# A change to a kernel

A Trainium2 kernel in Tile. Each change is traced through the code before it is run; then its result is given, and at the end why.

## The inputs

From the reference program:

~~~python
D_MODEL = 2048
BATCH = 1
SEQ = 512
DEPTH = 1
GRID_W = 64
CTX_LEN = 256
EPS = 1e-6
N_MOD = 6
RW_HEAD_DIM = 64
RW_WIDTH = D_MODEL // 2
RW_HEADS = RW_WIDTH // RW_HEAD_DIM
DECAY_LORA = 64
AAA_LORA = 64
GATE_LORA = 160
LNX_EPS = 64e-5
RW_STATE_COLS = 2 * RW_WIDTH + 2 * DECAY_LORA + 2 * AAA_LORA
RW_COLS = RW_STATE_COLS + RW_WIDTH + GATE_LORA
RET_WIDTH = D_MODEL - RW_WIDTH
RET_HEADS = 8
RET_HEAD_DIM = RET_WIDTH // RET_HEADS
RET_CHUNK = 128
ROPE_BASE = 10000.0
RET_STATE_COLS = 2 * RET_WIDTH
RET_COLS = 4 * RET_WIDTH
P_IN = RW_COLS + RET_COLS
D_MIX = RW_WIDTH + RET_WIDTH
D_FF = 5632
kernel_name = 'hybrid_rwkv7_retention_convglu_dit'
_first_inputs = setup_inputs
~~~

The reference program's inputs, by name, type and shape:

~~~text
x: float32 [1, 512, 2048]
c: float32 [1, 2048]
ctx: float32 [1, 256, 2048]
c_ctx: float32 [2048]
w_ada: float32 [1, 2048, 12288]
b_ada: float32 [1, 12288]
norm_pre_mix: float32 [1, 2048]
norm_post_mix: float32 [1, 2048]
norm_pre_ffn: float32 [1, 2048]
norm_post_ffn: float32 [1, 2048]
w_in: float32 [1, 2048, 7584]
rw_conv: float32 [1, 3, 3488]
rw_w0: float32 [1, 2, 1024]
rw_w_up: float32 [1, 2, 64, 1024]
rw_a0: float32 [1, 2, 1024]
rw_a_up: float32 [1, 2, 64, 1024]
rw_g_up: float32 [1, 160, 1024]
rw_k_k: float32 [1, 1024]
rw_k_a: float32 [1, 1024]
rw_r_k: float32 [1, 16, 64]
rw_lnx_w: float32 [1, 1024]
rw_lnx_b: float32 [1, 1024]
w_out: float32 [1, 2048, 2048]
ffn_w_gate: float32 [1, 2048, 5632]
ffn_w_up: float32 [1, 2048, 5632]
ffn_conv: float32 [1, 3, 3, 5632]
ffn_conv_b: float32 [1, 5632]
ffn_w_down: float32 [1, 5632, 2048]
~~~

## The kernel

This version passes the check below. Parts that the changes do not touch are left out, as marked.

~~~python
import math
from contextlib import ExitStack
from itertools import chain
import numpy as np
import concourse.bass as bass
from concourse import mybir
F32 = mybir.dt.float32
F32R = mybir.dt.float32r
AF = mybir.ActivationFunctionType
ALU = mybir.AluOpType
PSUM = bass.MemoryType.PSUM
DRAM = bass.MemoryType.DRAM
D = 2048
KT = D // 128
L = 512
LC = 256
NP = 8
NH = 8
NF = 44
NQ = 4
FQ = NF // NQ
CDEC = math.exp(-0.5)
T_WD, T_AD, T_K, T_V, T_R, T_G0, T_RK, T_RV, T_RQ, T_RG = 16, 17, 0, 8, 18, 26, 27, 35, 43, 51
PK_K, PK_A, PR_K, PLNW, PLNB, PW0, PA0, PNPRE, PNPOST, PFPRE, PFPOST, PCONV, PFCB, PFCW, PBADA = range(15)
PLEN = [NP, NP, NP, NP, NP, 2 * NP, 2 * NP, KT, KT, KT, KT, 28 * 3, NF, NF * 9, 96]
POFF = np.concatenate([[0], np.cumsum(PLEN)]).tolist()
NPAR = POFF[-1]
TILES = [0,0,6,6,6,6,7,7,6,6,4]
SRAW = 8
SW = 2
SPART = 9
SADA = 5
LOOK = 2
CTILES = 13
SPANS = [88.8, 103.4, 45.0, 45.0, 90.0, 14.0, 28.0, 12.0]
G1 = 1
ADAW = 5
ADA = 10
EV = 4
ORDER = ((False, 0), (True, 2), (True, 3), (True, 0), (True, 1), (False, 1), (False, 2), (False, 3))
LAG = 8
BACK = 1
Y = dict(p0=2, p1=1, d0=4, d1=1, d2=2, b=1, s0=1, s1=6, s2=2, s3=2, c0=1, c1=1, c2=1.5, c3=1.5, o1=1, o2=4)
HEADS = [2,2]
class Obj:
    pass
def flat(ap):
    return ap.rearrange("p s t -> p (s t)")
def pull(steps, n=None):
    while n is None or n > 0:
        if next(steps, None) is None:
            return
        n = n and n - 1
def drain(steps):
    for _ in steps:
        pass
def merge(streams):
    at = [0.0] * len(streams)
    left = list(range(len(streams)))
    while left:
        i = min(left, key=lambda j: at[j])
        t = next(streams[i][0], None)
        if t is None:
            left.remove(i)
        else:
            at[i] += t / streams[i][1]
            if i == 0:
                yield t
class Kernel:
    def __init__(self, tc, a, out):
        self.tc, self.nc, self.a, self.out = tc, tc.nc, a, out
        self.es = ExitStack()
    def pool(self, es, name, bufs=1, **kw):
        return es.enter_context(self.tc.tile_pool(name=name, bufs=bufs, **kw))
    def bank(self):
        return self.ps_rw.tile([128, 512], F32, name="bank")
    def gbank(self):
        return self.ps_g.tile([128, 512], F32, name="gbank")
    def obank(self):
        return self.ps_out.tile([128, 512], F32, name="obank")
    def cbank(self):
        return self.ps_c.tile([128, 512], F32, name="bank")
    def t2(self):
        return self.work.tile([128, 520], F32, name="t2", bufs=self.nt2)
    def o2(self):
        return self.work.tile([128, 512], F32, name="o2", bufs=2)
    def t4(self):
        return self.work.tile([128, 1024], F32, name="t4", bufs=2)
    def t1(self):
        return self.work.tile([128, 256], F32, name="t1", bufs=2)
    def sv(self):
        return self.work.tile([128, 2, 2, 128], F32, name="sv", bufs=3)
    def w(self):
        return self.work.tile([128, 256], F32, name="w", bufs=self.nw)
    def part(self, src, pool, bufs, rawp=None):
        nc, w = self.nc, SW if rawp else self.wk
        n, m = src.shape[1:]
        raw = (rawp or self.wp).tile([128, w, 128], F32, name="raw", bufs=SRAW if rawp else self.rbufs)
        nc.sync.dma_start(raw[:, 0:n, 0:m], src)
        hi = pool.tile([128, w, 128], F32R, name="whi", bufs=bufs)
        lo = pool.tile([128, w, 128], F32R, name="wlo", bufs=bufs)
        nc.scalar.copy(hi[:, 0:n, 0:m], raw[:, 0:n, 0:m])
        nc.vector.tensor_tensor(lo[:, 0:n, 0:m], raw[:, 0:n, 0:m], hi[:, 0:n, 0:m].bitcast(F32), op=ALU.subtract)
        return hi[:, :, 0:m], lo[:, :, 0:m]
    def weights(self, src, nk, pool=None):
        for k0 in range(0, nk, self.wk):
            n = min(self.wk, nk - k0)
            hi, lo = self.part(src[:, k0:k0 + n], pool or self.wp, self.wbufs)
            for k in range(n):
                yield k0 + k, hi[:, k], lo[:, k]
    def gemm(self, src, nk, xh, xl):
        m = src.shape[2]
        ps = self.gbank()
        n = xh(0).shape[1]
        o = ps[0:m, 0:n]
        for k, hi, lo in self.weights(src, nk):
            self.nc.tensor.matmul(o, hi, xh(k), start=(k == 0), stop=False)
            self.nc.tensor.matmul(o, hi, xl(k), start=False, stop=False)
            self.nc.tensor.matmul(o, lo, xh(k), start=False, stop=(k == nk - 1))
        return o
    def stream(self, srcs):
# ... lines 122 to 124 left out
        def load():
            src = next(blocks, None)
            if src is not None:
                n, m = src.shape[1:]
                raw = self.wp.tile([128, w, 128], F32, name="raw", bufs=self.rbufs)
                nc.sync.dma_start(raw[:, 0:n, 0:m], src)
                raws.append((raw, n, m))
        def cut():
            if raws:
                raw, n, m = raws.pop(0)
                hi = self.wp.tile([128, w, 128], F32R, name="whi", bufs=self.wbufs)
                lo = self.wp.tile([128, w, 128], F32R, name="wlo", bufs=self.wbufs)
                nc.scalar.copy(hi[:, 0:n, 0:m], raw[:, 0:n, 0:m])
                nc.vector.tensor_tensor(lo[:, 0:n, 0:m], raw[:, 0:n, 0:m], hi[:, 0:n, 0:m].bitcast(F32), op=ALU.subtract)
                parts.append((hi, lo, n, m))
                load()
# ... lines 141 to 144 left out
        while parts:
            hi, lo, n, m = parts.pop(0)
            for k in range(n):
                if k == 1:
                    cut()
                yield hi[:, k, 0:m], lo[:, k, 0:m]
    def split(self, src, hi, lo, bias=None):
        nc = self.nc
        if bias is None:
            nc.scalar.copy(hi, src)
            nc.vector.tensor_tensor(lo, src, hi.bitcast(F32), op=ALU.subtract)
        else:
            nc.scalar.activation(hi, src, AF.Identity, bias=bias)
            nc.vector.scalar_tensor_tensor(lo, src, bias, hi.bitcast(F32), op0=ALU.add, op1=ALU.subtract)
    def par(self, i, n=None):
        return self.prm[:, POFF[i]:POFF[i + 1]]
    def run(self):
        with ExitStack() as es:
            self.cp = self.pool(es, "const")
            self.dr = self.pool(es, "dram", space=DRAM)
            with ExitStack() as esw, ExitStack() as es1, ExitStack() as esx:
# ... lines 166 to 174 left out
                self.lo = [[kc.tile([128, LC], F32, name=f"{c}c") for c in ("tw", "ta")],
                           [self.keep.tile([128, 2, L], F32R, name=c) for c in ("tw", "ta")]]
# ... lines 177 to 199 left out
    def mixers(self, es, esw, esx, esc, whole):
        self.lp = None
        self.work, self.nt2 = self.pool(esc, "work_ctx", reuse_waits="tile"), 7
        self.nw = 2
        self.bw = self.pool(esc, "batch_ctx", reuse_waits="tile")
        nc_ = NP // 2
        ctx, tiles = self.ctx_tiles, self.lat_tiles
        steps = [lambda b=b: self.context(b) for b in range(nc_)] + [lambda p=p: self.latent(p) for p in range(NP)]
        ctx = ctx[2:]
        esa, ada = ExitStack(), iter(())
        B = steps[0]()
        drain(self.rw_prep(B))
        for i, n in enumerate(TILES):
# ... lines 213 to 224 left out
            elif not last:
                B = steps[i + 1]()
# ... lines 227 to 241 left out
            if i == nc_ - 1:
                esc.close()
                P = self.pool(es, "gate", reuse_waits="tile")
                self.sg0 = [P.tile([128, L], F32R, name=f"sg0{c}") for c in "hl"]
                self.sg1 = P.tile([96, L], F32R, name="sg1")
                self.work, self.nt2 = self.pool(es, "work", reuse_waits="tile"), 8
                self.nw = 3
                bw = self.bw = self.pool(es, "batch0", reuse_waits="tile")
                B = steps[nc_]()
                for t in self.rw_prep(B):
# ... lines 252 to 262 left out
        with ExitStack() as es1:
            bws = [bw, self.pool(es1, "batch1", side="right", reuse_waits="tile")]
            self.rp = self.pool(es1, "ret", side="right", reuse_waits="tile")
            self.lp = self.rp
            self.rope, heads = None, 0
            left = NP - px
            for i in range(left):
                old = B
                streams = [(chain(self.rw_chain(old), self.rw_out(old)), SPANS[3])]
                if i + 1 < left:
                    self.bw = bws[(i + 1) % 2]
                    B = self.latent(px + i + 1)
# ... lines 275 to 280 left out
        with ExitStack() as es1:
# ... lines 282 to 285 left out
            self.oh = [self.fp.tile([128, L], F32R, name=f"hh{k}") for k in range(KT)]
            self.ol = [self.fp.tile([128, L], F32R, name=f"hl{k}") for k in range(KT)]
            def back():
                for k in range(NP + heads):
                    t = self.rp.tile([128, L], F32, name="om", bufs=4)
                    self.nc.sync.dma_start(t, self.o_mix[k])
                    self.split(t, self.oh[k], self.ol[k])
                    yield 1
            todo = [self.retention(h, 1) for h in range(heads, NH)]
            drain(merge([(chain.from_iterable(todo[0::2]), 1), (chain([LAG], chain.from_iterable(todo[1::2])), 1), (back(), BACK)]))
    def const(self, name, pool=None, dtype=F32):
        src = self.a[name]
        t = (pool or self.cp).tile(list(src.shape), dtype, name="c_" + name)
        self.nc.sync.dma_start(t, src)
        return t
    def setup(self):
# ... lines 302 to 306 left out
        self.ones = self.cp.tile([128, 128], F32, name="ones")
        nc.vector.memset(self.ones, 1.0)
        self.eps = self.cp.tile([128, 1], F32, name="eps")
        nc.vector.memset(self.eps, 1e-6)
        self.sc = self.cp.tile([128, KT, 2], F32, name="sc")
        nc.scalar.activation(self.sc, self.cc, AF.Silu)
        self.s1 = self.cp.tile([128, KT, 2], F32, name="s1")
        self.sh1 = self.cp.tile([128, KT, 2], F32, name="sh1")
        self.mod = self.cp.tile([128, 4, KT], F32, name="mod")
        self.conv_w = self.par(PCONV).rearrange("p (t w) -> p t w", w=3)
        self.states = self.dr.tile([NP, 64, 2, 128], F32, name="states")
        self.kv_c = self.dr.tile([2, NP, 128, LC], F32, name="kv_c")
        self.kvr = self.dr.tile([3, NP, 128, L], F32, name="kvr")
        self.ret_s = self.dr.tile([NH, 128, 2, 128], F32, name="ret_s")
        self.ret_t = self.dr.tile([4, NH, 128, L], F32, name="ret_t")
        self.o_mix = self.dr.tile([KT, 128, L], F32, name="o_mix")
    def rw_setup(self):
# ... lines 324 to 331 left out
        self.kah = P.tile([128, NP], F32, name="kah")
        self.kam = P.tile([128, NP], F32, name="kam")
        self.w0h = P.tile([128, 2, NP], F32, name="w0h")
        self.a0h = P.tile([128, 2, NP], F32, name="a0h")
# ... lines 336 to 339 left out
        self.eps12 = P.tile([128, 1], F32, name="eps12")
        nc.vector.memset(self.eps12, 1e-12)
        self.epslnx = P.tile([128, 1], F32, name="epslnx")
        nc.vector.memset(self.epslnx, 64e-5)
    def ada_block(self, pool, src, tag="ada", bufs=3):
        nc = self.nc
        ps = self.bank()
        for k0 in range(0, KT, 4):
            w = pool.tile([128, 4, 256], F32, name=tag, bufs=bufs)
# ... lines 349 to 353 left out
        t = pool.tile([128, 256], F32, name=tag + "_t", bufs=2)
# ... lines 355 to 359 left out
    def rstd(self, pool, ss, n, width, name):
        nc = self.nc
        r = pool.tile([128, n], F32, name=name)
        nc.scalar.activation(r, ss, AF.Sqrt, scale=1.0 / width, bias=self.eps)
        nc.vector.reciprocal(r, r)
        return r
    def start(self):
        nc, a, sp = self.nc, self.a, self.sp
        self.scw = sp.tile([128, KT, 32], F32, name="scw")
# ... lines 369 to 371 left out
        xs, rs, last = [[], []], [], [None, None]
        accs = [sp.tile([128, n], F32, name=f"acc{n}") for _, _, n, _ in kinds]
        for k in range(KT):
            for i, (pool, name, n, tag) in enumerate(kinds):
                t = pool.tile([128, n], F32, name=f"{tag}r{k}", tag=f"{tag}{k}")
                nc.sync.dma_start(t, a[name][:, k])
                sq = sp.tile([128, n], F32, name=f"sq{n}", bufs=2) if k else accs[i]
# ... lines 379 to 394 left out
        tiles = (T_WD, T_AD, T_K, T_V)
# ... lines 396 to 398 left out
        def mod(k):
            pt = blocks[k] if k < LOOK else self.ada_block(sp, a["ada1"][k], bufs=SADA)
            nc.vector.tensor_scalar(self.sh1[:, k], pt[:, 0:2], b[:, 0, k:k + 1], None, op0=ALU.add)
            t = sp.tile([128, 2], F32, name="sc1", bufs=2)
            nc.vector.tensor_scalar(t, pt[:, 2:4], b[:, 1, k:k + 1], 1.0, op0=ALU.add, op1=ALU.add)
            nc.vector.tensor_scalar(self.s1[:, k], t, npre[:, k:k + 1], None, op0=ALU.mult)
            for i, (pool, n, c, his, los) in enumerate(((self.xc, LC, "c", self.xch, self.xcl), (self.xp, L, "x", self.xh, self.xl))):
                y = sp.tile([128, L], F32, name="y", bufs=2)[:, 0:n]
                nc.vector.scalar_tensor_tensor(y, xs[i][k], self.s1[:, k, 1 - i:2 - i], rs[i], op0=ALU.mult, op1=ALU.mult)
                his.append(pool.tile([128, n], F32R, name=f"{c}h{k}"))
                los.append(pool.tile([128, n], F32R, name=f"{c}l{k}", tag=f"{c}l{k}"))
                self.split(y, his[k], los[k], bias=self.sh1[:, k, 1 - i:2 - i])
# ... lines 411 to 427 left out
        def out(ctx, i):
            if i < 2:
                self.lora(ctx, i, pc[0][:, LC * i:LC * i + LC] if ctx else pl[i])
            else:
                self.rw_store(ctx, i - 2, 0, pc[1][:, LC * (i - 2):LC * (i - 2) + LC] if ctx else pl[i])
        kv = chain.from_iterable(f() for _, f in self.ctx_tiles[:2])
        for ctx, i in ORDER:
# ... lines 435 to 438 left out
    def proj(self, ctx):
        xh, xl = (self.xch, self.xcl) if ctx else (self.xh, self.xl)
        ps = self.gbank()
        for k in range(KT):
            hi, lo = next(self.wst)
            o = ps[0:hi.shape[1], 0:xh[0].shape[1]]
            self.nc.tensor.matmul(o, hi, xh[k], start=(k == 0), stop=False)
            self.nc.tensor.matmul(o, hi, xl[k], start=False, stop=False)
            self.nc.tensor.matmul(o, lo, xh[k], start=False, stop=(k == KT - 1))
            if k < KT - 1:
                yield
        return o
    def win(self, tile):
        return self.a["w_g1"] if tile is None else self.a["w_in"][tile]
    def conv3(self, ps, out, ci):
        nc = self.nc
        m, n = out.shape
        w = self.conv_w[0:m, ci]
        nc.scalar.activation(out, ps, AF.Copy, scale=w[:, 1:2])
        nc.vector.scalar_tensor_tensor(out[:, 1:n], ps[:, 0:n - 1], w[:, 0:1], out[:, 1:n], op0=ALU.mult, op1=ALU.add)
        nc.vector.scalar_tensor_tensor(out[:, 0:n - 1], ps[:, 1:n], w[:, 2:3], out[:, 0:n - 1], op0=ALU.mult, op1=ALU.add)
    def ev(self):
        return self.wp.tile([128, L], F32, name="ev", bufs=2)
    def lora(self, ctx, i, ps):
        nc = self.nc
        n = LC if ctx else L
        dst = self.lo[0 if ctx else 1][i]
# ... lines 466 to 473 left out
        hi, lo = (self.sp.tile([128, L], F32R, name=c) for c in ("lohi", "lolo"))
# ... lines 475 to 479 left out
    def rw_store(self, ctx, i, p, ps):
        t = self.ev()[:, 0:(LC if ctx else L)]
        self.conv3(ps, t, (T_K, T_V, T_R)[i] + p)
        self.nc.sync.dma_start(self.kv_c[i, p] if ctx else self.kvr[i, p], t)
    def rw_load(self, ctx, i, groups):
        t = self.work.tile([128, 8, 64], F32, name="kvr"[i])
        for s0, n, p in groups:
            self.nc.sync.dma_start(flat(t[:, s0:s0 + n]), self.kv_c[i, p] if ctx else self.kvr[i, p])
        return t
    def context(self, b):
        B = Obj()
        B.groups = [(0, 4, 2 * b), (4, 4, 2 * b + 1)]
        B.r, B.first, B.own = None, True, True
        return B
    def latent_tiles(self):
        def rw(p, i):
            return ((T_K, T_V, T_R)[i] + p,), lambda: self.rw_proj(False, i, p)
        tiles = [rw(0, 2)] + [rw(p, i) for p in range(1, NP) for i in range(3)]
        n = sum(TILES[2:4])
        tiles[n:n] = [((t,), lambda i=i: self.latent_gate(i)) for i, t in enumerate((T_G0, None))]
        return tiles + [(((T_RK, T_RV, T_RQ, T_RG)[i] + h,), lambda h=h, i=i: self.latent_ret(h, i)) for h in range(NH) for i in range(4)]
    def context_tiles(self):
        tiles = [((T_K, T_V)[i] + p,) for p in range(1, NP) for i in range(2)]
        tiles = [(t, lambda t=t: self.rw_proj(True, t[0] // NP, t[0] % NP)) for t in tiles]
        return tiles + [((T_RK + h, T_RV + h), lambda h=h: self.ret_context(h)) for h in range(NH)]
    def rw_proj(self, ctx, i, p):
        ps = yield from self.proj(ctx)
        self.rw_store(ctx, i, p, ps)
        yield
    def latent_ret(self, h, i):
        nc = self.nc
        ps = yield from self.proj(False)
        t = self.ev()
        nc.scalar.activation(t, ps, AF.Silu if i == 3 else AF.Copy)
        nc.sync.dma_start(self.ret_t[i, h], t)
        yield
# ... lines 516 to 529 left out
    def latent(self, p):
        B = Obj()
        B.groups = [(0, 8, p)]
        B.own = p % 2 == 0 or self.lp is None
        B.first = False
        B.r = True
        return B
# ... lines 537 to 550 left out
        vt = self.ev()[:, 0:256]
# ... lines 552 to 565 left out
    def retention(self, h, wide):
        nc, a, rp = self.nc, self.a, self.rp
        if self.rope is None:
            self.rope = rp.tile([128, 2, L], F32, name="rope")
            nc.sync.dma_start(self.rope, a["rope"])
        def tile(name, n=L, bufs=1 + wide):
            return rp.tile([128, n], F32, name=name, bufs=bufs)
        def ld(i, name, bufs=2):
            t = tile(name, bufs=bufs)
            nc.sync.dma_start(t, self.ret_t[i, h])
            return t
# ... lines 577 to 596 left out
        vt = tile("rvt").rearrange("p (c e) -> p c e", c=4)
# ... lines 598 to 612 left out
        def score(c):
            ps = self.bank()
            nc.tensor.matmul(ps, k[:, c * 128:(c + 1) * 128], q, start=True, stop=True)
            t = tile("prob", bufs=2 + 2 * wide)
            nc.vector.tensor_tensor(t, ps, dec[:, 384 - 128 * c:896 - 128 * c], op=ALU.mult)
            return t
        py = self.gbank()
# ... lines 620 to 649 left out
    def ada_rest(self, pool, m, nk=2, bufs=3, first=0, last=KT // 4):
# ... lines 651 to 653 left out
        def load():
            if todo:
                j, k0 = todo.pop(0)
                ws.append(pool.tile([128, nk, 512], F32, name="adaw", bufs=bufs))
                nc.sync.dma_start(ws[-1], self.a["ada2"][m, j, :, k0:k0 + nk])
# ... lines 659 to 662 left out
        for j in range(first, last):
            acc = pool.tile([128, 512], F32, name="adacc", bufs=min(nk, 2))
# ... lines 665 to 684 left out
    def mix_out(self):
        nc, a, mp = self.nc, self.a, self.mp
        oh, ol = self.oh, self.ol
        acc = mp.tile([128, L], F32, name="acc")
        ys = []
        ada = chain(self.ada_rest(mp, 0, first=G1), self.ada_rest(mp, 2))
        for c in range(KT):
            ps = self.gemm(a["w_out"][c], KT, lambda k: oh[k], lambda k: ol[k])
            sq = self.square(mp, ps)
            y = mp.tile([128, L], F32, name=f"y{c}")
# ... lines 695 to 706 left out
        self.x1 = self.dr.tile([KT, 128, L], F32, name="x1")
        ps = self.bank()
        for c in range(KT):
            x = mp.tile([128, L], F32, name="xin", bufs=12) if c < 12 else mp.tile([128, L], F32, name="ht", bufs=3) if c < 14 else mp.tile([128, L], F32, name="sqs", bufs=3)
# ... lines 711 to 715 left out
        self.hh = [self.fp.tile([128, L], F32R, name=f"hh{k}") for k in range(KT)]
        self.hl = [self.fp.tile([128, L], F32R, name=f"hl{k}") for k in range(KT)]
        first = [(self.gbank(), self.weights(src, KT, pool)) for src, pool in ((a["w_gate"][0], self.wp), (a["w_up_ffn"][0], mp))]
        self.first = [ps for ps, _ in first]
        for c in range(KT):
            t = mp.tile([128, L], F32, name="ht", bufs=3)
# ... lines 722 to 728 left out
    def square(self, pool, src):
        sq = pool.tile([128, L], F32, name="sqs", bufs=3)
        self.nc.scalar.activation(sq, src, AF.Square)
        return sq
    def scale_add(self, y, g, r, x, c):
        self.nc.vector.scalar_tensor_tensor(y, y, g, r, op0=ALU.mult, op1=ALU.mult)
        (self.nc.gpsimd if c % 2 else self.nc.vector).tensor_tensor(y, y, x, op=ALU.add)
    def ffn(self):
# ... lines 737 to 740 left out
        for i in range(2):
            gpad = qp.tile([128, 10, 66], F32, name=f"grid{i}")
            nc.gpsimd.memset(gpad, 0.0)
            grids.append(gpad)
        yacc = [qp.tile([128, L], F32, name=f"yf{c}") for c in range(KT)]
        xh, xl = (lambda k: self.hh[k]), (lambda k: self.hl[k])
        ss = qp.tile([128, L], F32, name="ss")
        ada = self.ada_rest(qp, 3, 1, 2)
        for q in range(NQ):
            dh = [qp.tile([128, L], F32R, name=f"dh{j}") for j in range(FQ)]
            dl = [qp.tile([128, L], F32R, name=f"dl{j}") for j in range(FQ)]
            for j in range(FQ):
# ... lines 753 to 756 left out
                acc = qp.tile([128, 8, 64], F32, name="cacc", bufs=2)
# ... lines 758 to 761 left out
                s = qp.tile([128, L], F32, name="sil", bufs=2)
                nc.scalar.activation(s, flat(acc), AF.Silu)
                pu = self.gemm(a["w_up_ffn"][f], KT, xh, xl) if f else self.first[1]
                hid = qp.tile([128, L], F32, name="hid", bufs=2)
# ... lines 766 to 771 left out
            for c in range(KT):
# ... lines 773 to 777 left out
                if q == NQ - 1:
                    sq = self.square(qp, yacc[c])
                    if c == 0:
                        nc.gpsimd.tensor_copy(ss, sq)
                    elif c < KT - 1:
                        nc.vector.tensor_tensor(ss, ss, sq, op=ALU.add)
# ... lines 784 to 787 left out
        for c in range(KT):
            x = self.fp.tile([128, L], F32, name=f"hh{c}")
# ... lines 790 to 792 left out
    def rw_prep(self, B):
        nc, work = self.nc, self.work
        ctx = B.r is None
        B.k, B.v = (self.rw_load(ctx, i, B.groups) for i in range(2))
        if not ctx:
            B.r = self.rw_load(ctx, 2, B.groups)
        if ctx:
            up = {}
            for s0, n, p in B.groups:
                up[p] = work.tile([128, 2, 128], F32, name="up", bufs=2)
                for d in range(2):
                    nc.sync.dma_start(up[p][64 * d:64 * d + 64], self.a["ups"][p, 64 * d:64 * d + 64, d])
            def low(ps, d, i):
                for s0, n, p in B.groups:
                    r = slice(64 * d, 64 * d + 64)
                    nc.tensor.matmul(ps[:, s0 * 64:(s0 + n) * 64], up[p][r, i], self.lo[0][i][r], start=True, stop=True)
        else:
            raw = self.t2()[:, 0:512].rearrange("p (d i c) -> p d i c", d=2, i=2)
            nc.sync.dma_start(raw, self.a["ups"][B.groups[0][2], :, 0:2])
            uh = work.tile([128, 2, 2, 128], F32R, name="uh")
            ul = work.tile([128, 2, 128], F32R, name="ul")
            nc.scalar.copy(uh, raw)
            for i in range(2):
                r = slice(64 * i, 64 * i + 64)
                nc.vector.tensor_tensor(ul[r], raw[r, :, i], uh[r, :, i].bitcast(F32), op=ALU.subtract)
            def low(ps, d, i):
                r = slice(64 * i, 64 * i + 64)
                t = self.lo[1][i][:, d]
                nc.tensor.matmul(ps, uh[:, d, i], t, start=True, stop=False)
                nc.tensor.matmul(ps, ul[r, d], t[r], start=False, stop=True)
        sq = self.t2()
        for s0, n, p in B.groups:
            nc.scalar.activation(sq[:, s0 * 64:(s0 + n) * 64], flat(B.k[:, s0:s0 + n]), AF.Square, scale=self.k_k[:, p:p + 1])
        ps = self.bank()
        yield Y["p0"]
        nc.tensor.matmul(ps, self.ones_blk, sq[:, 0:512], start=True, stop=True)
        n1 = self.t2()
        nc.scalar.activation(n1[:, 0:512], ps, AF.Sqrt, bias=self.eps12)
        n2 = self.t2()
        nc.vector.reciprocal(n2[:, 0:512], n1[:, 0:512])
        B.kkn = work.tile([128, 8, 64], F32, name="kkn")
# ... lines 834 to 836 left out
        B.sw, B.sa = [], []
        for d in range(2):
            pz = self.bank()
            low(pz, d, 0)
            s = self.t2()
            sv3 = s.rearrange("p (s t) -> p s t", t=65)
            z = 0 if d == 0 else 64
            nc.gpsimd.memset(sv3[:, :, z:z + 1], 0.0)
            sv = sv3[:, :, 1 - d:65 - d]
            for s0, n, p in B.groups:
                nc.scalar.activation(sv[:, s0:s0 + n], pz[:, s0 * 64:(s0 + n) * 64].rearrange("p (s t) -> p s t", t=64),
                                     AF.Tanh, bias=self.w0h[:, d, p:p + 1], scale=0.5)
            nc.vector.tensor_scalar(sv, sv, 1.0, None, op0=ALU.add)
            B.sw.append(s)
            yield Y["p1"]
            pz = self.bank()
            low(pz, d, 1)
            a = self.t2()
            for s0, n, p in B.groups:
                nc.scalar.activation(a[:, s0 * 64:(s0 + n) * 64], pz[:, s0 * 64:(s0 + n) * 64], AF.Tanh, bias=self.a0h[:, d, p:p + 1], scale=0.5)
            B.sa.append(a)
            yield Y["p1"]
    def rw_fill(self, B):
        nc, work = self.nc, self.work
        ctx = B.r is None
        B.rt = self.bw.tile([128, 2, 8, 128], F32, name="rt")
        B.vt = B.rt[0:64, 0] if ctx else self.bw.tile([128, 8, 128], F32, name="vt")[64:128]
        pv = self.bank()
        for j in range(4):
            nc.tensor.matmul(pv[:, j * 128:(j + 1) * 128], flat(B.v[:, 2 * j:2 * j + 2]), self.centre, start=True, stop=True)
        pvv = pv.rearrange("p (j c) -> p j c", c=128)
        nc.vector.tensor_copy(B.vt[:, 1::2], pvv[64:128])
        nc.scalar.copy(B.vt[:, 0::2], pvv[0:64])
        B.xa, B.bkt = [], []
        B.nt = work.tile([128, 16, 64], F32, name="nt") if B.own else self.lp.tile([128, 16, 64], F32, name="nt1")
        B.lc = self.bw.tile([64, 8, 2, 2], F32, name="lc")
        B.kd = None
        for d in range(2):
            yield from self.rw_dir(B, d)
        if not ctx:
            yield from self.rw_bonus(B)
        yield from self.rw_solve(B)
    def rw_bonus(self, B):
        nc, p = self.nc, B.groups[0][2]
        bt = B.kd[:, 0:512]
        nc.vector.scalar_tensor_tensor(bt, bt, self.r_k[:, p:p + 1], flat(B.r), op0=ALU.mult, op1=ALU.mult)
        yield Y["b"]
        pb = self.bank()
        nc.tensor.matmul(pb, self.ones_blk, bt, start=True, stop=True)
        nc.vector.tensor_tensor(bt, pb, flat(B.v), op=ALU.mult)
    def rw_dir(self, B, d):
        nc, work = self.nc, self.work
        ctx = B.r is None
        c = self.t2()
        s = B.sw[d]
        if d == 0:
            nc.vector.tensor_tensor_scan(c, self.smask, s, 0.0, op0=ALU.mult, op1=ALU.add)
        else:
            nc.vector.tensor_tensor_scan(c[:, ::-1], self.smask, s[:, ::-1], 0.0, op0=ALU.mult, op1=ALU.add)
        lam, ilam = self.t2(), self.t2()
        nc.scalar.activation(lam, c, AF.Exp, scale=-CDEC / 2)
        nc.scalar.activation(ilam, c, AF.Exp, scale=CDEC / 2)
# ... lines 899 to 902 left out
        for s0, n, p in B.groups:
            o = B.lc[:, s0:s0 + n, d] if d == 0 else B.lc[:, s0:s0 + n, d][:, ::-1]
            for h in range(2):
                nc.gpsimd.tensor_copy(o[:, :, h], lend[64 * h:64 * h + 64, s0:s0 + n])
        a = B.sa[d]
        u = self.t2()
        for s0, n, p in B.groups:
            sl = slice(s0 * 64, (s0 + n) * 64)
            nc.scalar.activation(u[:, sl], a[:, sl], AF.Identity, scale=self.kah[:, p:p + 1], bias=self.kam[:, p:p + 1])
        kd = self.lp.tile([128, 512], F32, name="kd", bufs=2) if self.lp and d == 0 else self.t2()
        kdv = kd[:, 0:512].rearrange("p (s t) -> p s t", t=64)
        nc.vector.tensor_tensor(kd[:, 0:512], u[:, 0:512], flat(B.k), op=ALU.mult)
        if not ctx:
            if d == 0:
                B.kd = kd
            else:
                nc.gpsimd.tensor_tensor(B.kd[:, 0:512], B.kd[:, 0:512], kd[:, 0:512], op=ALU.add)
        bk = (self.lp or self.work).tile([128, 1024], F32, name="bk" if self.lp else "t4", bufs=1 if self.lp else 2).rearrange("p (s c) -> p s c", c=128)
        nc.vector.tensor_tensor(bk[:, :, 64:128], kdv, iinc, op=ALU.mult)
        b = self.t2()
        nc.vector.scalar_tensor_tensor(b[:, 0:512], a[:, 0:512], 1.0, flat(B.kkn), op0=ALU.add, op1=ALU.mult)
        nc.vector.scalar_tensor_tensor(bk[:, :, 0:64], b[:, 0:512].rearrange("p (s t) -> p s t", t=64), -0.5, iinc, op0=ALU.mult, op1=ALU.mult)
        W = 64 if ctx else 128
        xa = self.bw.tile([128, 8, 2, W], F32, name=f"xa{d}")
        B.xa.append(xa)
        own = xa[:, :, 0]
        nc.vector.tensor_tensor(own[:, :, 0:64], B.kkn, lprev, op=ALU.mult)
        if not ctx:
            nc.vector.tensor_tensor(own[:, :, 64:128], B.r, linc, op=ALU.mult)
        bkt = self.bw.tile([128, 8, 128], F32, name=f"bkt{d}")
        B.bkt.append(bkt)
        for q in range(2):
            yield Y["d0"] if q == 0 else Y["d1"]
            pt = self.bank()
            for j in range(4):
                nc.tensor.transpose(pt[:, j * 128:(j + 1) * 128], bk[:, 4 * q + j], self.ident)
            nc.scalar.copy(flat(bkt[:, 4 * q:4 * q + 4]), pt)
        nc.vector.tensor_copy(xa[0:64, :, 1], xa[64:128, :, 0])
        ns = 512 // W
        mask = self.cmask[:, d, 0:W]
        rb = B.rt[0:64, d].rearrange("p s (h c) -> p s h c", h=2)
        nt = B.nt[64 * d:64 * d + 64].rearrange("p (s h) c -> p s h c", h=2)
        for q in range(8 // ns):
            sl = slice(q * ns, (q + 1) * ns)
            banks = []
            yield Y["d2"]
            for h in range(2):
                pg = self.bank()
                hr = slice(64 * h, 64 * h + 64)
                for j in range(ns):
                    nc.tensor.matmul(pg[:, j * W:(j + 1) * W], bk[hr, q * ns + j], own[hr, q * ns + j], start=True, stop=True)
                banks.append(pg)
            for h in range(2):
                pv = banks[h].rearrange("p (u c) -> p u c", c=W)
                nc.vector.tensor_tensor(nt[:, sl, h], pv[0:64, :, 0:64], mask[0:64, None, 0:64].broadcast_to([64, ns, 64]), op=ALU.mult)
                if not ctx:
                    nc.vector.tensor_tensor(rb[:, sl, h], pv[0:64, :, 64:128], mask[0:64, None, 64:128].broadcast_to([64, ns, 64]), op=ALU.mult)
                nc.vector.tensor_tensor(xa[64:128, sl, h], pv[64:128], mask[64:128, None, :].broadcast_to([64, ns, W]), op=ALU.mult)
    def rw_solve(self, B):
        nc, work = self.nc, self.work
        z = self.t4()
        for d in range(2):
            rows = slice(64 * d, 64 * d + 64)
            src = B.nt[rows].rearrange("p u (a t) -> p t a u", a=2)
            dst = z[rows].rearrange("p (i j) -> p i j" if d == 0 else "p (j i) -> p i j", i=32)
            nc.vector.transpose(dst.rearrange("p i (a u) -> p i a u", a=2), src)
        zz = z.rearrange("p (i j) -> p i j", i=32)
        nc.vector.memset(z[:, 0:1024:33], 1.0)
        for j in range(1, 31):
            n = 31 - j
            t = self.t1()[:, 0:n * j].rearrange("p (i c) -> p i c", c=j)
            nc.vector.tensor_tensor(t, zz[:, j + 1:32, j:j + 1].broadcast_to([128, n, j]), zz[:, j:j + 1, 0:j].broadcast_to([128, n, j]), op=ALU.mult)
            nc.vector.tensor_tensor(zz[:, j + 1:32, 0:j], zz[:, j + 1:32, 0:j], t, op=ALU.add)
            yield Y["s0"]
        B.tt = B.rt.rearrange("p d s (h c) -> p d (s h) c", h=2)
        tx = self.t4().rearrange("p (u c) -> p u c", c=64)
        for d in range(2):
            rows = slice(64 * d, 64 * d + 64)
            byi, byj = z[rows].rearrange("p (i j) -> p i j", i=32), z[rows].rearrange("p (i j) -> p j i", i=32)
            first, other = (byi, byj) if d == 0 else (byj, byi)
            for src, dst in ((first, B.tt[64:128, d]), (other, tx[rows])):
                nc.vector.transpose(dst.rearrange("p u (a t) -> p t a u", a=2), src.rearrange("p t (a u) -> p t a u", a=2))
        v1 = self.t2()[:, 0:512]
        yield Y["s1"]
        c0, c1, lo, hi = slice(0, 32), slice(32, 64), slice(64, 96), slice(96, 128)
        sides = ((lo, c1, hi, c0, slice(0, 32)), (hi, c0, lo, c1, slice(96, 128)))
        p1 = self.cbank()
        for u in range(16):
            for d, (er, ec, pr, oc, xr) in enumerate(sides):
                nc.tensor.matmul(p1[pr, u * 32:(u + 1) * 32], B.nt[xr, u, ec], tx[xr, u, oc], start=True, stop=True)
        nc.scalar.copy(v1[64:128], p1[64:128])
        yield Y["s2"]
        p2 = self.cbank()
        for u in range(16):
            for d, (er, ec, pr, oc, xr) in enumerate(sides):
                nc.tensor.matmul(p2[er, u * 32:(u + 1) * 32], v1[pr, u * 32:(u + 1) * 32], B.tt[pr, d, u, ec], start=True, stop=True)
        for d, (er, ec, pr, oc, xr) in enumerate(sides):
            nc.gpsimd.memset(B.tt[pr, d, :, oc], 0.0)
            nc.scalar.copy(B.tt[er, d, :, ec], p2[er].rearrange("p (u c) -> p u c", c=32))
        yield Y["s3"]
    def rw_chain(self, B):
        nc, work = self.nc, self.work
        ctx = B.r is None
        if not ctx:
            B.py = self.obank()
        cur = {}
        def load(st, slots, first):
            sv = self.sv()
            for d in range(2):
                nc.gpsimd.tensor_copy(sv[64:128, :, d], B.vt[:, slots[d]][:, None, :].broadcast_to([64, 2, 128]))
            return sv
        nsteps = B.groups[0][1]
        for i in range(nsteps):
            for s0, n, p in B.groups:
                st = s0 + i
                slots = (st, s0 + n - 1 - i)
                if i == 0:
                    sv = load(st, slots, True)
                    if B.first:
                        nc.gpsimd.memset(sv[0:64, 0], 0.0)
                    else:
                        nc.sync.dma_start(sv[0:64, 0], self.states[p])
                else:
                    sv = cur[p]
                pw = self.cbank()
                for d in range(2):
                    for h in range(2):
                        q = slice((2 * d + h) * 64, (2 * d + h + 1) * 64)
                        nc.tensor.matmul(pw[0:64, q], B.xa[d][:, slots[d], h, 0:64], sv[:, 0, d, h * 64:h * 64 + 64], start=True, stop=True)
                w = self.w()
                nc.scalar.copy(w[64:128], pw[0:64, 0:256])
                yield Y["c0"]
                pu = self.cbank()
                for d in range(2):
                    for h in range(2):
                        q = slice((2 * d + h) * 64, (2 * d + h + 1) * 64)
                        nc.tensor.matmul(pu[0:64, q], B.tt[64:128, d, slots[d] * 2 + h], w[64:128, q], start=True, stop=True)
                nc.scalar.copy(sv[0:64, 1].rearrange("p d c -> p (d c)"), pu[0:64, 0:256])
                yield Y["c1"]
                last = i == nsteps - 1
                if not (last and not ctx):
                    pn = self.cbank()
                    for d in range(2):
                        for h in range(2):
                            q = slice((2 * d + h) * 64, (2 * d + h + 1) * 64)
                            nc.tensor.matmul(pn[0:64, q], B.bkt[d][:, slots[d], h * 64:h * 64 + 64], sv[:, 1, d, h * 64:h * 64 + 64], start=True, stop=True)
                    t = self.w()[0:64]
                    nc.vector.tensor_tensor(t, pn[0:64, 0:256], sv[0:64, 0].rearrange("p d c -> p (d c)"), op=ALU.add)
                    if last:
                        dst = self.w().rearrange("p (d c) -> p d c", d=2)[0:64]
                    else:
                        nx = load(st + 1, (slots[0] + 1, slots[1] - 1), False)
                        cur[p] = nx
                        dst = nx[0:64, 0]
                    nc.vector.tensor_tensor(dst.rearrange("p d (h c) -> p (d h) c", h=2), t.rearrange("p (u c) -> p u c", c=64),
                                            B.lc[:, st].rearrange("p d h -> p (d h)")[:, :, None].broadcast_to([64, 4, 64]), op=ALU.mult)
                    if last:
                        nc.sync.dma_start(self.states[p], dst)
                    elif ctx:
                        yield Y["c2"]
                if not ctx:
                    for d in range(2):
                        rb = B.rt[0:64, d].rearrange("p s (h c) -> p s h c", h=2)
                        for h in range(2):
                            o = B.py[64 * h:64 * h + 64, slots[d] * 64:slots[d] * 64 + 64]
                            nc.tensor.matmul(o, sv[:, 0, d, h * 64:h * 64 + 64], B.xa[d][:, slots[d], h, 64:128], start=(i == 0 and d == 0), stop=False)
                            nc.tensor.matmul(o, sv[0:64, 1, d, h * 64:h * 64 + 64], rb[:, slots[d], h], start=False, stop=(last and d == 1))
                    yield Y["c3"]
    def rw_out(self, B):
        nc = self.nc
        p = B.groups[0][2]
        raw = self.w().rearrange("p (i c) -> p i c", i=2)
        nc.sync.dma_start(raw, self.a["upg"][p])
        up = self.work.tile([128, 3, 128], F32R, name="upgs")
        nc.scalar.copy(up[:, 0:2], raw)
        nc.vector.tensor_tensor(up[:, 2], raw[:, 0], up[:, 0].bitcast(F32), op=ALU.subtract)
        nc.vector.tensor_tensor(up[64:96, 1], raw[64:96, 1], up[64:96, 1].bitcast(F32), op=ALU.subtract)
        sd = self.o2()
        nc.scalar.activation(sd, B.py, AF.Square)
        y = self.o2()
        nc.scalar.copy(y, B.py)
        yield Y["o1"]
        pvar = self.bank()
        nc.tensor.matmul(pvar, self.ones_blk, sd, start=True, stop=True)
        nc.scalar.activation(sd, pvar, AF.Sqrt, scale=1.0 / 64, bias=self.epslnx)
        nc.vector.reciprocal(sd, sd)
        nc.vector.scalar_tensor_tensor(y, y, self.lnx_w[:, p:p + 1], sd, op0=ALU.mult, op1=ALU.mult)
        nc.vector.scalar_tensor_tensor(y, y, self.lnx_b[:, p:p + 1], B.kd[:, 0:512], op0=ALU.add, op1=ALU.add)
        yield Y["o2"]
        pg = self.bank()
        nc.tensor.matmul(pg, up[:, 0], self.sg0[0], start=True, stop=False)
        nc.tensor.matmul(pg, up[:, 0], self.sg0[1], start=False, stop=False)
        nc.tensor.matmul(pg, up[:, 2], self.sg0[0], start=False, stop=False)
        nc.tensor.matmul(pg, up[0:96, 1], self.sg1, start=False, stop=True)
        nc.vector.tensor_tensor(y, y, pg, op=ALU.mult)
        nc.sync.dma_start(self.o_mix[p], y)
def _constants():
# ... lines 1100 to 1114 left out
    for d, (s, t) in enumerate(((i[:, None], i[None]), (i[None], i[:, None]))):
        cm[:, d, 0:64] = np.tile(s < t, (2, 1))
        cm[:, d, 64:] = np.tile(s <= t, (2, 1))
# ... lines 1118 to 1131 left out
    c["rgam"] = np.exp((n + 1)[None] * lg[:, None]).astype(f)
    inv = 10000.0 ** (-np.arange(32, dtype=np.float64) / 32)
    t = np.arange(L)
    ar, ac = inv[:, None] * (t // 64)[None], inv[:, None] * (t % 64)[None]
    cos = np.concatenate([np.cos(ar)] * 2 + [np.cos(ac)] * 2)
    sin = np.concatenate([-np.sin(ar), np.sin(ar), -np.sin(ac), np.sin(ac)])
    c["rope"] = np.stack([cos, sin], 1).astype(f)
    return c
def _layout(i):
    def cols(w):
        k, n = w.shape
        return np.ascontiguousarray(w.reshape(k // 128, 128, n // 128, 128).transpose(2, 1, 0, 3))
    def vec(v):
        return v.reshape(-1, 128).T
# ... lines 1146 to 1163 left out
    upg[0:96, 1] = np.tile(i["rw_g_up"][0][128:160], (3, 1))
# ... lines 1165 to 1174 left out
def kernel(**inputs):
# ... lines 1176 to 1181 left out
    aps = {k: nc.dram_tensor(k, v.shape, mybir.dt.from_np(v.dtype), kind="ExternalInput").ap() for k, v in arrays.items()}
    out = nc.dram_tensor("out", (128, KT, L), F32, kind="ExternalOutput").ap()
# ... lines 1184 to 1188 left out
~~~

## The check

Each version is built for the chip and then run in the instruction-level simulator with its race detector on. The run must end, and the outputs must be finite and agree with the reference within bounds. A version can fail by a data race, a semaphore race, a deadlock, NaN or inf, wrong values, a read of memory that it has not written, or a refusal by the build. The simulator fills memory that was never written with NaN and refuses most reads of bytes that still belong to an earlier tile. Tile gives a tile its slot at its first write; tiles of one tag take their slots in the order in which the code first writes them, while other ready work may be reordered; a deadlock over slots is found when the kernel is built. The race detector takes semaphore waits and drains, with what follows from them, as order. Queue order serves between TensorE's matmuls and transposes, except in the row-tile case below; on another engine it does not order a compute instruction's write after an earlier compute instruction's read, whatever the distance. It also counts as data races, when nothing orders them, two engines on one PSUM bank and 32-partition quadrant, reads included; two matmuls from different row tiles of one tiling mode into one bank and quadrant; and two Pool instructions in which different Q7 cores both read or both write the same 16 partitions, the cores being counted from each operand's start partition. A wait on an engine's compute instruction covers its earlier compute instructions. Most reads of SBUF or PSUM bytes last written under another tensor's name are refused, padding included.

## Change 1, to the kernel above

~~~diff
--- before.py
+++ after.py
@@ -859,8 +859,9 @@
     def rw_fill(self, B):
         nc, work = self.nc, self.work
         ctx = B.r is None
-        B.rt = self.bw.tile([128, 2, 8, 128], F32, name="rt")
-        B.vt = B.rt[0:64, 0] if ctx else self.bw.tile([128, 8, 128], F32, name="vt")[64:128]
+        B.tt = self.bw.tile([128, 16, 64], F32, name="tt")
+        B.rt = self.bw.tile([128, 1 if ctx else 2, 8, 128], F32, name="rt")
+        B.vt = B.rt[64:128, 0]
         pv = self.bank()
         for j in range(4):
             nc.tensor.matmul(pv[:, j * 128:(j + 1) * 128], flat(B.v[:, 2 * j:2 * j + 2]), self.centre, start=True, stop=True)
@@ -940,7 +941,7 @@
         nc.vector.tensor_copy(xa[0:64, :, 1], xa[64:128, :, 0])
         ns = 512 // W
         mask = self.cmask[:, d, 0:W]
-        rb = B.rt[0:64, d].rearrange("p s (h c) -> p s h c", h=2)
+        rb = None if ctx else B.rt[0:64, d].rearrange("p s (h c) -> p s h c", h=2)
         nt = B.nt[64 * d:64 * d + 64].rearrange("p (s h) c -> p s h c", h=2)
         for q in range(8 // ns):
             sl = slice(q * ns, (q + 1) * ns)
@@ -974,31 +975,30 @@
             nc.vector.tensor_tensor(t, zz[:, j + 1:32, j:j + 1].broadcast_to([128, n, j]), zz[:, j:j + 1, 0:j].broadcast_to([128, n, j]), op=ALU.mult)
             nc.vector.tensor_tensor(zz[:, j + 1:32, 0:j], zz[:, j + 1:32, 0:j], t, op=ALU.add)
             yield Y["s0"]
-        B.tt = B.rt.rearrange("p d s (h c) -> p d (s h) c", h=2)
-        tx = self.t4().rearrange("p (u c) -> p u c", c=64)
-        for d in range(2):
-            rows = slice(64 * d, 64 * d + 64)
-            byi, byj = z[rows].rearrange("p (i j) -> p i j", i=32), z[rows].rearrange("p (i j) -> p j i", i=32)
-            first, other = (byi, byj) if d == 0 else (byj, byi)
-            for src, dst in ((first, B.tt[64:128, d]), (other, tx[rows])):
-                nc.vector.transpose(dst.rearrange("p u (a t) -> p t a u", a=2), src.rearrange("p t (a u) -> p t a u", a=2))
+        tt, t2 = B.tt, self.t4().rearrange("p (u c) -> p u c", c=64)
+        for src, dst in ((zz, tt), (z.rearrange("p (i j) -> p j i", i=32), t2)):
+            nc.vector.transpose(dst.rearrange("p u (a t) -> p t a u", a=2), src.rearrange("p t (a u) -> p t a u", a=2))
         v1 = self.t2()[:, 0:512]
         yield Y["s1"]
-        c0, c1, lo, hi = slice(0, 32), slice(32, 64), slice(64, 96), slice(96, 128)
-        sides = ((lo, c1, hi, c0, slice(0, 32)), (hi, c0, lo, c1, slice(96, 128)))
+        c0, c1, q = slice(0, 32), slice(32, 64), [slice(32 * i, 32 * i + 32) for i in range(4)]
+        sides = ((tt, t2, q[0], c1, q[1], c0, q[0]), (t2, tt, q[3], c0, q[2], c1, q[3]))
         p1 = self.cbank()
         for u in range(16):
-            for d, (er, ec, pr, oc, xr) in enumerate(sides):
-                nc.tensor.matmul(p1[pr, u * 32:(u + 1) * 32], B.nt[xr, u, ec], tx[xr, u, oc], start=True, stop=True)
-        nc.scalar.copy(v1[64:128], p1[64:128])
+            for inv, tr, er, ec, pr, oc, xr in sides:
+                nc.tensor.matmul(p1[pr, u * 32:(u + 1) * 32], B.nt[xr, u, ec], tr[xr, u, oc], start=True, stop=True)
+        for inv, tr, er, ec, pr, oc, xr in sides:
+            nc.scalar.copy(v1[pr], p1[pr])
         yield Y["s2"]
         p2 = self.cbank()
         for u in range(16):
-            for d, (er, ec, pr, oc, xr) in enumerate(sides):
-                nc.tensor.matmul(p2[er, u * 32:(u + 1) * 32], v1[pr, u * 32:(u + 1) * 32], B.tt[pr, d, u, ec], start=True, stop=True)
-        for d, (er, ec, pr, oc, xr) in enumerate(sides):
-            nc.gpsimd.memset(B.tt[pr, d, :, oc], 0.0)
-            nc.scalar.copy(B.tt[er, d, :, ec], p2[er].rearrange("p (u c) -> p u c", c=32))
+            for inv, tr, er, ec, pr, oc, xr in sides:
+                nc.tensor.matmul(p2[er, u * 32:(u + 1) * 32], v1[pr, u * 32:(u + 1) * 32], inv[pr, u, ec], start=True, stop=True)
+        for inv, tr, er, ec, pr, oc, xr in sides:
+            nc.gpsimd.memset(tt[pr, :, oc], 0.0)
+            if inv is not tt:
+                nc.scalar.copy(tt[er, :, oc], inv[er, :, oc])
+                nc.scalar.copy(tt[pr, :, ec], inv[pr, :, ec])
+            nc.scalar.copy(tt[er, :, ec], p2[er].rearrange("p (u c) -> p u c", c=32))
         yield Y["s3"]
     def rw_chain(self, B):
         nc, work = self.nc, self.work
@@ -1025,18 +1025,18 @@
                 else:
                     sv = cur[p]
                 pw = self.cbank()
-                for d in range(2):
-                    for h in range(2):
-                        q = slice((2 * d + h) * 64, (2 * d + h + 1) * 64)
-                        nc.tensor.matmul(pw[0:64, q], B.xa[d][:, slots[d], h, 0:64], sv[:, 0, d, h * 64:h * 64 + 64], start=True, stop=True)
+                for h in range(2):
+                    q = slice(h * 64, h * 64 + 64)
+                    for d in range(2):
+                        nc.tensor.matmul(pw[64 * d:64 * d + 64, q], B.xa[d][:, slots[d], h, 0:64], sv[:, 0, d, q], start=True, stop=True)
                 w = self.w()
-                nc.scalar.copy(w[64:128], pw[0:64, 0:256])
+                nc.scalar.copy(w[:, 0:128], pw[:, 0:128])
                 yield Y["c0"]
                 pu = self.cbank()
-                for d in range(2):
-                    for h in range(2):
-                        q = slice((2 * d + h) * 64, (2 * d + h + 1) * 64)
-                        nc.tensor.matmul(pu[0:64, q], B.tt[64:128, d, slots[d] * 2 + h], w[64:128, q], start=True, stop=True)
+                for h in range(2):
+                    for d in range(2):
+                        q, r = slice((2 * d + h) * 64, (2 * d + h + 1) * 64), slice(64 * d, 64 * d + 64)
+                        nc.tensor.matmul(pu[0:64, q], B.tt[r, slots[d] * 2 + h], w[r, h * 64:h * 64 + 64], start=True, stop=True)
                 nc.scalar.copy(sv[0:64, 1].rearrange("p d c -> p (d c)"), pu[0:64, 0:256])
                 yield Y["c1"]
                 last = i == nsteps - 1
@@ -1063,10 +1063,11 @@
                 if not ctx:
                     for d in range(2):
                         rb = B.rt[0:64, d].rearrange("p s (h c) -> p s h c", h=2)
+                        o = [B.py[64 * h:64 * h + 64, slots[d] * 64:slots[d] * 64 + 64] for h in range(2)]
                         for h in range(2):
-                            o = B.py[64 * h:64 * h + 64, slots[d] * 64:slots[d] * 64 + 64]
-                            nc.tensor.matmul(o, sv[:, 0, d, h * 64:h * 64 + 64], B.xa[d][:, slots[d], h, 64:128], start=(i == 0 and d == 0), stop=False)
-                            nc.tensor.matmul(o, sv[0:64, 1, d, h * 64:h * 64 + 64], rb[:, slots[d], h], start=False, stop=(last and d == 1))
+                            nc.tensor.matmul(o[h], sv[:, 0, d, h * 64:h * 64 + 64], B.xa[d][:, slots[d], h, 64:128], start=(i == 0 and d == 0), stop=False)
+                        for h in range(2):
+                            nc.tensor.matmul(o[h], sv[0:64, 1, d, h * 64:h * 64 + 64], rb[:, slots[d], h], start=False, stop=(last and d == 1))
                     yield Y["c3"]
     def rw_out(self, B):
         nc = self.nc
~~~

### Trace

1. The hunks in order.
- `rw_fill`: new tile `B.tt` [128,16,64], tag "tt", in `self.bw`. `rt` becomes [128,1,8,128] for context and stays [128,2,8,128] for latent. `B.vt` moves to `B.rt[64:128, 0]` and tag "vt" goes.
- `rw_dir`: `rb` is None for context.
- `rw_solve`: two 128-partition transposes into `tt` and `t2`. The `p1` and `p2` matmuls now use quadrants q[0], q[1] (d=0) and q[3], q[2] (d=1). There are two `v1` copies and two extra ScalarE copies for d=1.
- `rw_chain`, `pw`: output partitions 64d..64d+63, columns h*64. `w[:, 0:128]` is copied whole.
- `rw_chain`, `pu`: operands `B.tt[r]` and `w[r]` with r = 64d..64d+63; output `pu[0:64, q]`; d is the inner loop.
- `rw_chain`, `B.py`: the four matmuls per d are regrouped.

2. Space. Latent: "vt" (4 KiB per partition) goes and "tt" (16*64*4 = 4 KiB) comes, net 0. Context: rt drops from 8 to 4 KiB and tt adds 4 KiB, net 0. No growth.

3. `B.vt` and `rb`. Is `rt[64:128, 0]` written before `load` reads it? `tensor_copy(B.vt[:, 1::2], ...)` and `scalar.copy(B.vt[:, 0::2], ...)` write all 8 slots under the name rt. The inverse used to be written into rt[64:128]; it now goes to tt, so vt survives. `rb` occupies `rt[0:64, d]`, disjoint partitions, and is touched only under `if not ctx`. The GpSimd copy now reads 64:128 and writes 64:128 for context too. Closed by those two copies.

4. The transposes. Old d=0: byi to tt, byj to tx. Old d=1: byj to tt, byi to tx. New: byi to `tt`, byj to `t2` on all 128 partitions. DVE transposes work in 32×32 blocks, so the rows stay in their quadrant. For d=0, inv=tt (byi) and tr=t2 (byj). For d=1, inv=t2 (byj) and tr=tt (byi). Both match the old roles. `z` is fully written beforehand by the two transposes of `B.nt`, and both destinations are written over 16*64 columns.

5. `p1`. d=0: `B.nt[0:32]`, `t2[0:32]`, row tile 0, output partitions 32:64. d=1: `B.nt[96:128]`, `tt[96:128]`, row tile 96, output partitions 64:96. These are two row tiles in one bank; do they share a quadrant? They write quadrants 1 and 2, so no. The columns u*32 for u=0, 7, 15 are 0:32, 224:256, 480:512, inside the bank. Every matmul has start and stop, so nothing accumulates. The copies `v1[32:64]` and `v1[64:96]` are exactly the rows `p2` reads.

6. `p2`. d=0: `v1[32:64]`, `tt[32:64, u, 32:64]`, row tile 32, output quadrant 0. d=1: `v1[64:96]`, `t2[64:96, u, 0:32]`, row tile 64, output quadrant 3. The quadrants differ again. Assembly for d=0: memset `tt[32:64,:,0:32]`, copy `tt[0:32,:,32:64]` from p2, diagonals already in place. For d=1: memset `tt[64:96,:,32:64]`; `tt[96:128,:,32:64]` and `tt[64:96,:,0:32]` come from t2; `tt[96:128,:,0:32]` comes from p2. All four blocks are set, in the old pattern shifted. `p1` reads `tt[96:128,u,32:64]` before ScalarE overwrites it; this is a cross-engine write after read on one tile, which Tile tracks, and the code issues the read first. The values hold.

7. `pw`. Operands `B.xa[d][:, slot, h, 0:64]` and `sv[:, 0, d, q]` span 128 partitions, one row tile at 0. Outputs: (h0,d0) rows 0:64 cols 0:64; (h0,d1) rows 64:128 cols 0:64; then cols 64:128 for h=1. These are column tiles only. All of `pw[:, 0:128]` is written, so the copy into `w[:, 0:128]` reads nothing unwritten, and `w[r, h*64:...]` picks direction d, head h, as intended.

8. `pu`. Before, all four matmuls read `B.tt[64:128, ...]` and `w[64:128, q]`: one row tile at 64, with queue order serving. The first trip now, context b=0, i=0, group (0,4,0), slots (0,3):
- h0,d0: `tt[0:64, 0]`, `w[0:64, 0:64]`, row tile 0, out `pu[0:64, 0:64]`.
- h0,d1: `tt[64:128, 6]`, `w[64:128, 0:64]`, row tile 64, out `pu[0:64, 128:192]`.
- h1,d0: `tt[0:64, 1]`, row tile 0, out cols 64:128.
- h1,d1: `tt[64:128, 7]`, row tile 64, out cols 192:256.
A middle trip (i=2, slots 2,1) and the last (i=3, slots 3,0) change only the tt index. All four have K=64, M=64, the same tiling mode, and all write the one bank from `self.cbank()`, quadrants 0 and 1.

9. Does anything order the second matmul after the first? The Trainium skill, "TensorE: Matmul & The Clock Gate", states that the row position of a tile follows the start partition of the operands, so these are row tiles 0 and 64. The Trainium skill, "PSUM — Partial Sum Buffer", states that different row tiles may not access one bank at once, that software has to synchronise them, and that disjoint columns do not help. The lines between `pu = self.cbank()` and the `scalar.copy` hold no wait. Tile gives two TensorE instructions on one bank queue order only. Both matmuls depend on the single `scalar.copy(w[:, 0:128], ...)` and on tt writes made earlier; neither wait covers completion of the other matmul. So the pair (h0,d0), (h0,d1) is two row tiles into one bank and quadrant, unordered.

10. `B.py`. The order per d is now K=128 into rows 0:64, K=128 into rows 64:128, then K=64 into each. All operands start at partition 0, so one row position. start=True occurs at i=0, d=0 for h=0 (quadrants 0-1) and h=1 (quadrants 2-3), each the first matmul in its quadrants, so neither clears the other's bits. Later slots find the bits clear and overwrite, then add. The sums are the same.

11. Weighing. Space, initialisation and the block algebra close in steps 2 to 7 and 10. The lines of `mixers` that call `rw_chain` for context are left out, but the latent call is printed and runs the same `pu` loop. The conflict in step 9 arises on the first chain step on every schedule and matches the row-tile case the race detector counts. No build refusal follows from the printed lines. The run is expected to stop on a data race in the `pu` bank.

Verdict before the run: it fails with a data race (chance of passing: 4 in 100).

### Result

The version failed with a data race.

~~~text
PsumBankConflict: PSUM bank conflict (core 0): PE WRITE(bank_2924) and the earlier PE WRITE(bank_2924) both use PSUM bank 3, partitions 0-31, and nothing orders them: the earlier instruction is PE instruction #1363 and engine PE is only synchronized with PE instructions through #1359. PSUM collision: two Tensor Engine matmuls from different row tiles (stationary operands at SBUF partitions 0 and 64, tiling mode 64x64) write the same PSUM bank quadrant (partitions 0-63 and 0-63) without ordering. The PE array runs different row tiles of one tiling mode concurrently; on trn2 this is NRT error 1004 (PSUM_COLLISION) at 4 or more fp32 columns per matmul and silently wrong sums at 1-2 columns.
Prior Instruction I-2925 :  PE Matmult wait:S[Pool_49]>=28 out=[dt.float32@bank_2924_set:[[512, 64], [1, 64]]] in=[dt.float32@w_2894_set:[[256, 64], [1, 64]], dt.float32@tt_1925_set:[[1024, 64], [1, 64]]] start_tensor_calc=True stop_tensor_calc=True tile_size=(64, 64) tile_position=(0, 0) 
Current Instruction I-2926 :  PE Matmult wait:S[Pool_49]>=29 out=[dt.float32@bank_2924_set+128:[[512, 64], [1, 64]]] in=[dt.float32@w_2894_set+16384:[[256, 64], [1, 64]], dt.float32@tt_1925_set+65920:[[1024, 64], [1, 64]]] start_tensor_calc=True stop_tensor_calc=True tile_size=(64, 64) tile_position=(64, 0) 
~~~

## Trying a fix

Step 9 of the trace already found this fault. I-2925 and I-2926 are the `pu` matmuls (h0,d0) and (h0,d1), at `tile_position` (0, 0) and (64, 0); both write partitions 0-63 of `bank_2924`. A repair can give the two directions separate quadrants or order the pair.

~~~diff
--- before.py
+++ after.py
@@ -1036,7 +1036,8 @@
                 for h in range(2):
                     for d in range(2):
-                        q, r = slice((2 * d + h) * 64, (2 * d + h + 1) * 64), slice(64 * d, 64 * d + 64)
-                        nc.tensor.matmul(pu[0:64, q], B.tt[r, slots[d] * 2 + h], w[r, h * 64:h * 64 + 64], start=True, stop=True)
-                nc.scalar.copy(sv[0:64, 1].rearrange("p d c -> p (d c)"), pu[0:64, 0:256])
+                        q, r = slice(h * 64, h * 64 + 64), slice(64 * d, 64 * d + 64)
+                        nc.tensor.matmul(pu[r, q], B.tt[r, slots[d] * 2 + h], w[r, q], start=True, stop=True)
+                for d in range(2):
+                    nc.scalar.copy(sv[0:64, 1, d], pu[64 * d:64 * d + 64, 0:128])
                 yield Y["c1"]
                 last = i == nsteps - 1
~~~

Direction 0 now writes quadrants 0-1 from row tile 0, and direction 1 writes quadrants 2-3 from row tile 64, so no quadrant sees two row tiles. Two copies fill the same 64 by 256 part of `sv`; the second shifts partitions, as the old `w` copy did. No tile or bank is added. The main risk is a fault in the latent `rw_solve`, which the first stop hid. Chance of passing: 86 in 100.

The patched version passed the check.

The run confirms that the build and the simulator, race detector included, accept the split by quadrant through context and latent chains; the patched version was not run on a chip. The patch cures the reported fault by removing the shared quadrant, adds no wait between the matmuls, and keeps the change. It gives up the single copy out of `pu`, now two ScalarE copies. The printed lines show no other place that needs it.

## Why change 1 failed

The rule comes from the message and the Trainium skill, "PSUM — Partial Sum Buffer": two row tiles of one tiling mode may not write one bank and quadrant unsynchronised. The original kernel read `B.tt[64:128, ...]` and `w[64:128, q]` in all four matmuls, one row tile, so queue order served.

A chip would be harmed by the failing version: the page reports error 1004 from 4 fp32 columns, and these matmuls write 64. In the repair both row tiles still use one bank: the message's rule is per quadrant, while the vendor guide cited on that page forbids the same bank.

The trace in hindsight. Steps 8 and 9 decided it, and both hold: the pair they name is the one reported. Step 8's first trip rested on the left-out context call in `mixers`; the `tt` indices 0 and 6 mean slots (0,3), which confirms a context chain, though the message does not name the batch. The patched version keeps the code of steps 2 to 7 and 10, so those places satisfy the simulator. Steps 5 and 6 closed on differing quadrants alone and did not weigh the vendor's per-bank wording; the pass leaves that open for the chip. The trace named no second fault, and the run showed none.

To carry over. When a change moves matmul operands to different start partitions, list the row tile, bank and output quadrants of each matmul in the group. Two row tiles of one tiling mode writing one bank and quadrant are not ordered by the queue, even at disjoint columns.
